# Expert weight streaming on the sync queue: how the six pieces of a pair's load are paced and which semaphores count them

A Trainium2 kernel in raw Bass, reviewed for correctness before it was run.

## The reference

~~~python
import jax
import jax.numpy as jnp
from jax import lax
import numpy as np
D_MODEL = 1024
BATCH = 1
SEQ = 128
DEPTH = 1
DEC_BATCH = 1
DEC_SEQ = 512
PAST_LEN = 128
GRID_W = 64
D_MIX = D_MODEL
C_CONV = D_MIX // 2
CONV_K = 31
N_HEADS = 4
D_NOPE = 128
D_ROPE = 64
D_V = 128
D_ATT = N_HEADS * D_V
Q_LORA = 384
KV_LORA = 256
IN_COLS = 2 * C_CONV + Q_LORA + KV_LORA + D_ROPE
SPLITS = (2 * C_CONV, 2 * C_CONV + Q_LORA, 2 * C_CONV + Q_LORA + KV_LORA)
N_GROUPS = 4
E_PER_GROUP = 8
N_EXPERTS = N_GROUPS * E_PER_GROUP
TOP_K = 2
D_EXPERT = 256
ROPE_BASE = 10000.0
EPS = 1e-6
Q_BLOCK = 128
ATT_SCALE = (D_NOPE + D_ROPE) ** -0.5
kernel_name = "hymba_conformer_mla_hiermoe_diffusion_step"
def _rmsnorm(x, g):
    xf = x.astype(jnp.float32)
    y = xf * lax.rsqrt(jnp.mean(xf * xf, axis=-1, keepdims=True) + EPS)
    return (y * g.astype(jnp.float32)).astype(x.dtype)
def _layernorm(x, g, b):
    xf = x.astype(jnp.float32)
    mu = jnp.mean(xf, axis=-1, keepdims=True)
    var = jnp.mean(jnp.square(xf - mu), axis=-1, keepdims=True)
    y = (xf - mu) * lax.rsqrt(var + EPS)
    return (y * g.astype(jnp.float32) + b.astype(jnp.float32)).astype(x.dtype)
def _adaln(cvec, w_ada, b_ada):
    m = jax.nn.silu(cvec) @ w_ada + b_ada
    return tuple(t[:, None, :] for t in jnp.split(m, 6, axis=-1))
def _modulate(x, g, shift, scale):
    return _rmsnorm(x, g) * (1.0 + scale) + shift
def _axial_tables(rows):
    row = jnp.repeat(jnp.arange(rows, dtype=jnp.float32), GRID_W)
    col = jnp.tile(jnp.arange(GRID_W, dtype=jnp.float32), rows)
    n_freq = D_ROPE // 4
    freqs = ROPE_BASE ** (-jnp.arange(n_freq, dtype=jnp.float32) / n_freq)
    ang_r = (row[:, None] * freqs)[:, None, :]
    ang_c = (col[:, None] * freqs)[:, None, :]
    return (jnp.cos(ang_r), jnp.sin(ang_r), jnp.cos(ang_c), jnp.sin(ang_c))
def _rot_half(x, cos, sin):
    x1, x2 = jnp.split(x, 2, axis=-1)
    cos = cos.astype(x.dtype)
    sin = sin.astype(x.dtype)
    return jnp.concatenate([x1 * cos - x2 * sin, x2 * cos + x1 * sin], axis=-1)
def _rope2d(x, tabs):
    cos_r, sin_r, cos_c, sin_c = tabs
    xr, xc = jnp.split(x, 2, axis=-1)
    return jnp.concatenate([_rot_half(xr, cos_r, sin_r), _rot_half(xc, cos_c, sin_c)], axis=-1)
def _conformer_conv(u, w_dw, b_dw, ln_g, ln_b):
    a, g = jnp.split(u, 2, axis=-1)
    h = a * jax.nn.sigmoid(g)
    h = lax.conv_general_dilated(
        h, w_dw[:, None, :].astype(h.dtype), window_strides=(1,),
        padding=[(CONV_K // 2, CONV_K // 2)],
        dimension_numbers=("NWC", "WIO", "NWC"), feature_group_count=C_CONV)
    h = h + b_dw
    return jax.nn.silu(_layernorm(h, ln_g, ln_b))
def _mla_queries(u_q, q_norm_g, w_uq):
    b, t, _ = u_q.shape
    q = (_rmsnorm(u_q, q_norm_g) @ w_uq).reshape(b, t, N_HEADS, D_NOPE + D_ROPE)
    return q[..., :D_NOPE], q[..., D_NOPE:]
def _mla_decompress(ckv, w_ukv):
    b, s, _ = ckv.shape
    kv = (ckv @ w_ukv).reshape(b, s, N_HEADS, D_NOPE + D_V)
    return kv[..., :D_NOPE], kv[..., D_NOPE:]
def _mla_attend(q_nope, q_rope, k_nope, k_rope, v):
    b, t = q_nope.shape[0], q_nope.shape[1]
    nb = t // Q_BLOCK
    qn = q_nope.reshape(b, nb, Q_BLOCK, N_HEADS, D_NOPE).transpose(1, 0, 2, 3, 4)
    qr = q_rope.reshape(b, nb, Q_BLOCK, N_HEADS, D_ROPE).transpose(1, 0, 2, 3, 4)
    def block(args):
        qn_b, qr_b = args
        s = (jnp.einsum('bqhd,bkhd->bhqk', qn_b, k_nope)
             + jnp.einsum('bqhr,bkr->bhqk', qr_b, k_rope))
        p = jax.nn.softmax(s.astype(jnp.float32) * ATT_SCALE, axis=-1).astype(v.dtype)
        return jnp.einsum('bhqk,bkhd->bqhd', p, v)
    o = lax.map(block, (qn, qr))
    return o.transpose(1, 0, 2, 3, 4).reshape(b, t, D_ATT)
def _token_mix(h, w_in, w_dw, b_dw, ln_g, ln_b, q_norm_g, kv_norm_g, w_uq, w_ukv, w_out,
               tabs, ctx_ckv, ctx_krope):
    u = h @ w_in
    u_conv, u_q, u_kv, u_kr = jnp.split(u, SPLITS, axis=-1)
    conv_out = _conformer_conv(u_conv, w_dw, b_dw, ln_g, ln_b)
    q_nope, q_rope = _mla_queries(u_q, q_norm_g, w_uq)
    ckv = _rmsnorm(u_kv, kv_norm_g)
    k_rope = u_kr
    if tabs is None:
        ckv_keys, kr_keys = ckv, k_rope
    else:
        q_rope = _rope2d(q_rope, tabs)
        k_rope = _rope2d(k_rope[:, :, None, :], tabs)[:, :, 0]
        ckv_keys = jnp.concatenate([ctx_ckv.astype(ckv.dtype), ckv], axis=1)
        kr_keys = jnp.concatenate([ctx_krope.astype(k_rope.dtype), k_rope], axis=1)
    k_nope, v = _mla_decompress(ckv_keys, w_ukv)
    att = _mla_attend(q_nope, q_rope, k_nope, kr_keys, v)
    out = jnp.concatenate([conv_out, att], axis=-1) @ w_out
    return out, ckv, k_rope
def _hier_moe(h, w_rg, b_rg, w_re, b_re, w_gate, w_up, w_down):
    b, t, d = h.shape
    xt = h.reshape(-1, d)
    g_prob = jax.nn.softmax((xt @ w_rg).astype(jnp.float32) + b_rg.astype(jnp.float32), axis=-1)
    g_top, g_idx = lax.top_k(g_prob, 1)
    e_logits = ((xt @ w_re).astype(jnp.float32) + b_re.astype(jnp.float32)).reshape(-1, N_GROUPS, E_PER_GROUP)
    e_sel = jnp.take_along_axis(e_logits, g_idx[:, :, None], axis=1)[:, 0]
    e_top, e_idx = lax.top_k(jax.nn.softmax(e_sel, axis=-1), TOP_K)
    e_w = e_top / jnp.sum(e_top, axis=-1, keepdims=True) * g_top
    expert_id = g_idx * E_PER_GROUP + e_idx
    gates = jnp.sum(jax.nn.one_hot(expert_id, N_EXPERTS, dtype=jnp.float32) * e_w[..., None], axis=1)
    gates = gates.astype(xt.dtype)
    out = jnp.zeros_like(xt)
    for e in range(N_EXPERTS):
        he = jax.nn.silu(xt @ w_gate[e]) * (xt @ w_up[e])
        out = out + gates[:, e:e + 1] * (he @ w_down[e])
    return out.reshape(b, t, d)
def setup_inputs(seed: int = 0) -> dict:
    key = jax.random.key(seed)
    ks = jax.random.split(key, 32)
    f = jnp.float32
    L, D = DEPTH, D_MODEL
    def nrm(k, shape, scale):
        return jax.random.normal(k, shape, f) * scale
    return {
        "x_prompt": nrm(ks[0], (BATCH, SEQ, D), 1.0),
        "x_sample": nrm(ks[1], (DEC_BATCH, DEC_SEQ, D), 1.0),
        "cache_ckv": nrm(ks[2], (DEC_BATCH, L, PAST_LEN, KV_LORA), 1.0),
        "cache_krope": nrm(ks[3], (DEC_BATCH, L, PAST_LEN, D_ROPE), 1.0),
        "c": nrm(ks[4], (DEC_BATCH, D), 1.0),
        "c_ctx": nrm(ks[5], (D,), 1.0),
        "w_ada": nrm(ks[6], (L, D, 6 * D), 0.5 * D ** -0.5),
        "b_ada": nrm(ks[7], (L, 6 * D), 0.02),
        "g_pre1": 1.0 + nrm(ks[8], (L, D), 0.05),
        "g_post1": 1.0 + nrm(ks[9], (L, D), 0.05),
        "g_pre2": 1.0 + nrm(ks[10], (L, D), 0.05),
        "g_post2": 1.0 + nrm(ks[11], (L, D), 0.05),
        "w_in": nrm(ks[12], (L, D, IN_COLS), D ** -0.5),
        "w_dw": nrm(ks[13], (L, CONV_K, C_CONV), CONV_K ** -0.5),
        "b_dw": nrm(ks[14], (L, C_CONV), 0.02),
        "conv_ln_g": 1.0 + nrm(ks[15], (L, C_CONV), 0.05),
        "conv_ln_b": nrm(ks[16], (L, C_CONV), 0.02),
        "q_norm_g": 1.0 + nrm(ks[17], (L, Q_LORA), 0.05),
        "kv_norm_g": 1.0 + nrm(ks[18], (L, KV_LORA), 0.05),
        "w_uq": nrm(ks[19], (L, Q_LORA, N_HEADS * (D_NOPE + D_ROPE)), Q_LORA ** -0.5),
        "w_ukv": nrm(ks[20], (L, KV_LORA, N_HEADS * (D_NOPE + D_V)), KV_LORA ** -0.5),
        "w_out": nrm(ks[21], (L, D_MIX, D), D_MIX ** -0.5),
        "w_rg": nrm(ks[22], (L, D, N_GROUPS), D ** -0.5),
        "b_rg": nrm(ks[23], (L, N_GROUPS), 0.01),
        "w_re": nrm(ks[24], (L, D, N_EXPERTS), D ** -0.5),
        "b_re": nrm(ks[25], (L, N_EXPERTS), 0.01),
        "w_gate": nrm(ks[26], (L, N_EXPERTS, D, D_EXPERT), D ** -0.5),
        "w_up": nrm(ks[27], (L, N_EXPERTS, D, D_EXPERT), D ** -0.5),
        "w_down": nrm(ks[28], (L, N_EXPERTS, D_EXPERT, D), D_EXPERT ** -0.5),
    }
def reference(x_prompt, x_sample, cache_ckv, cache_krope, c, c_ctx, w_ada, b_ada,
              g_pre1, g_post1, g_pre2, g_post2, w_in, w_dw, b_dw, conv_ln_g, conv_ln_b,
              q_norm_g, kv_norm_g, w_uq, w_ukv, w_out, w_rg, b_rg, w_re, b_re,
              w_gate, w_up, w_down):
    rows = x_sample.shape[1] // GRID_W
    tabs = _axial_tables(rows)
    xp, xs = x_prompt, x_sample
    new_ckv, new_krope = [], []
    for l in range(DEPTH):
        mix_w = (w_in[l], w_dw[l], b_dw[l], conv_ln_g[l], conv_ln_b[l], q_norm_g[l],
                 kv_norm_g[l], w_uq[l], w_ukv[l], w_out[l])
        moe_w = (w_rg[l], b_rg[l], w_re[l], b_re[l], w_gate[l], w_up[l], w_down[l])
        sh1, sc1, gt1, sh2, sc2, gt2 = _adaln(c_ctx[None, :], w_ada[l], b_ada[l])
        h = _modulate(xp, g_pre1[l], sh1, sc1)
        out, ckv, krope = _token_mix(h, *mix_w, None, None, None)
        xp = xp + gt1 * _rmsnorm(out, g_post1[l])
        h = _modulate(xp, g_pre2[l], sh2, sc2)
        xp = xp + gt2 * _rmsnorm(_hier_moe(h, *moe_w), g_post2[l])
        new_ckv.append(ckv)
        new_krope.append(krope)
        sh1, sc1, gt1, sh2, sc2, gt2 = _adaln(c, w_ada[l], b_ada[l])
        h = _modulate(xs, g_pre1[l], sh1, sc1)
        out, _, _ = _token_mix(h, *mix_w, tabs, cache_ckv[:, l], cache_krope[:, l])
        xs = xs + gt1 * _rmsnorm(out, g_post1[l])
        h = _modulate(xs, g_pre2[l], sh2, sc2)
        xs = xs + gt2 * _rmsnorm(_hier_moe(h, *moe_w), g_post2[l])
    state_ckv = jnp.stack(new_ckv, axis=1)
    state_krope = jnp.stack(new_krope, axis=1)
    return (xp, xs, state_ckv, state_krope)
_drawn_inputs = setup_inputs
def setup_inputs(seed=0):
    import zlib
    import numpy as np
    out = dict(_drawn_inputs(seed))
    spreads = {}
    factors = {'g_post2': 3.971, 'q_norm_g': 4.838, 'b_re': 3.15}
    for name, (base, spread) in spreads.items():
        noise = np.random.default_rng([zlib.crc32(name.encode()), seed]).standard_normal(out[name].shape)
        drawn = base * np.exp(spread * noise) if base else spread * noise
        out[name] = jnp.asarray(drawn.astype(out[name].dtype))
    for name, factor in factors.items():
        out[name] = (out[name] * factor).astype(out[name].dtype)
    return out
~~~

## The kernel before

This version failed with a semaphore race:

~~~text
SemaphoreRace: SP (I-110) waits for semaphore $191 w00 >= 16, which can be met by SP (I-107) (incremented it to 16) and also by SP (I-108) (incremented it to 32): on hardware the wait may pass after either.
~~~

Parts that the change does not touch are left out, as marked.

~~~python
from contextlib import ExitStack
import numpy as np
import concourse.bass as bass
from concourse import mybir
F32 = mybir.dt.float32
BF16 = mybir.dt.bfloat16
I32 = mybir.dt.int32
ALU = mybir.AluOpType
ACT = mybir.ActivationFunctionType
AX = mybir.AxisListType
P = 128
D = 1024
KD = D // P
TP, TS, PAST = 128, 512, 128
T = TP + TS
NT = T // P
NKEY = TP + PAST + TS
KT = NKEY // P
C = 512
CM = C // P
TAPS = 31
HALF = TAPS // 2
H, DN, DR, DV = 4, 128, 64, 128
QL, KVL = 384, 256
QM, KM = QL // P, KVL // P
QKR = QL + KVL + DR
SCALE = float(DN + DR) ** -0.5
EPS = 1e-6
G, EG, E = 4, 8, 32
FE = 256
KF = FE // P
ROWS = 64
ROUNDS = T // ROWS
PAIRS = E // 2
PAD = 4096
LOOPED = (PAIRS - 6) // 2
PADW = HALF + TP + HALF + TS + HALF
CONVW = PADW - 2 * HALF
SAMP0 = TP + HALF
CHUNK = 512
NCH = 6 * D // CHUNK
ADA = [(0, 4), (4, 2), (6, 2), (8, 2), (10, 2)]
RING = 3
UNITS = H * NT
C_ID, C_DUP, C_TRI, C_CS, C_RANK, C_IDB, C_TOK, C_EPS = 0, 128, 256, 384, 1024, 1060, 1092, 1102
C_N = 1103
# ... lines 47 to 68 left out
LN_AT = {16: "lnm", 18: "lnv"}
POST = ["P0", "P1", "P2", "ht0", "P3", "rt0", "ht1", "P4", "rl0", "rt1", "ht2", "rl1", "rt2", "ht3", "rl2", "rt3",
# ... lines 71 to 89 left out
def hybrid_layer(nc, i, outs):
# ... lines 91 to 93 left out
    with ExitStack() as ctx:
        def sb(name, shape, dt=F32):
            return ctx.enter_context(nc.sbuf_tensor(name, shape, dt))
        def sem(name):
            return ctx.enter_context(nc.semaphore(name))
        def dram(name, shape, dt=F32):
            return nc.dram_tensor(name, shape, dt, kind="Internal").ap()
# ... lines 101 to 118 left out
        R1, W, HM, QW, CQ = (arena[:, sum(sizes[:n]):sum(sizes[:n + 1])] for n in range(5))
        ones = sb("ones", [P, P])
        onesb = sb("onesb", [P, P], BF16)
        trib = sb("trib", [P, P], BF16)
        cT = sb("cT", [P, 2, KD])
        csT = sb("csT", [P, KD, 32])
        wr = sb("wr", [P, KD, G + E])
        rbias = sb("rbias", [G + E, 1])
        modT = sb("modT", [P, 4, 4, 2])
        stat = sb("stat", [P, 8, NT])
        vecT = sb("vecT", [P, 17])
        wdw = sb("wdw", [P, CM * TAPS])
        amax = sb("amax", [P, 2, UNITS])
        asum = sb("asum", [P, 2, UNITS])
        wsel = sb("wsel", [P, 2, NT])
        slot_i = sb("slot_i", [P, 2, NT], I32)
        tok_i = sb("tok_i", [P, 2, NT], I32)
        ids = sb("ids", [P, ROUNDS, PAIRS], I32)
        idg = sb("idg", [P, ROUNDS, PAIRS], I32)
        idx = sb("idx", [P, 6], I32)
        extra = sb("extra", [1, 2 * PAIRS], I32)
        idx_r = sb("idx_r", [P, 2 * NT], I32)
        x_rg = sb("x_rg", [P, KD, G])[:]
        x_re = sb("x_re", [P, KD, E])[:]
        ident = cst[:, C_ID:C_ID + P]
        dup = cst[:, C_DUP:C_DUP + P]
        CS = cst[:, C_CS:C_CS + T]
        eps = cst[:, C_EPS:C_EPS + 1]
        wC = part(W, 0, KD, 2 * C)
        wQ = part(W, KD * 2 * C, KD, QKR)
        acc = part(W, 0, CM, CONVW)
        o = CM * CONVW
        sq = part(W, o, 5, T)
        rB = part(W, o + 5 * T, 2, T)
        wkr = part(W, o + 7 * T, KD, P)
        assert o + 7 * T + KD * P <= KD * 2 * C
        wo = part(W, o, KD, D)
        ring = part(R1, 0, RING, KD, CHUNK)
        qn = part(R1, 0, H, T)
        qr = part(R1, 2560, H, T)
        kn = part(R1, 5120, H, NKEY)
        kr = part(R1, 8192, NKEY)
        vv = part(R1, 8960, KT, H * DV)
        wuq = part(QW, 0, QM, H * (DN + DR))
        wukv = part(QW, 2304, KM, H * (DN + DV))
        wqr = part(QW, 4352, QM * H, P)
        gg1 = part(QW, 0, 2, D)
        a2 = part(QW, 2048, 2, D)
        h2T = [part(QW, 4096, KD, P), part(W, CM * CONVW + KD * D, KD, P)]
        wdrow = QW[0:TAPS, 4352:4352 + C]
        vrow = QW[0:17, 4352 + C:4352 + C + P]
        hT = part(HM, 0, KD, T)
        mixT = hT
        xn = part(CQ, 0, NT, D)
        rows = part(CQ, NT * D, NCH, P)
        grow = part(CQ, NT * D + NCH * P, 8, P)
        hc = part(CQ, 0, CM, PADW)
        o = CM * PADW
        sg = part(CQ, o, 2, T)
        qa = part(CQ, o, QM, T)
        ck = part(CQ, o + QM * T, KM, NKEY)
        tk = part(CQ, o + QM * T + KM * NKEY, T)
        ckr = part(CQ, o + QM * T + KM * NKEY + T, P)
        cckv = part(CQ, o + QM * T + KM * NKEY + T + P, KVL)
        sto = part(CQ, o + QM * T + KM * NKEY + T + P + KVL, KVL + DR)
        assert o + QM * T + KM * NKEY + T + P + 2 * KVL + DR <= 7936
        pr = part(CQ, o, 2, T)
        pT = part(CQ, o + 2 * T, 5, TS)
        pTp = part(CQ, o + 2 * T + 5 * TS, P)
        lsq = part(HM, 0, CM, T)
        mB = part(QW, 5120, CONVW)
        sB = part(CQ, 2048, CONVW)
        b2 = part(CQ, 0, 2, D)
        po = part(CQ, o, 2, D)
        h2 = part(CQ, o + 2 * D, 2, D)
        lg = CQ[0:G + E, o + 4 * D:o + 4 * D + P]
        assert o + 4 * D + P <= 7936
        L = part(CQ, o + 4 * D + P, NT, G + E)
        rt = part(CQ, o, 12, NT * E)
        rt_e = rt[:, 11, 0:NT * (G + 1)].rearrange("p (t g) -> p t g", g=G + 1)
        maskb = sb("maskb", [P, NT, E], BF16)
        SLOT = 2 * 3 * KD * FE
        slots = [part(arena, n * SLOT, 2, 3, KD * FE) for n in range(3)]
        xg = part(CQ, 0, 2, D)
        xT = part(CQ, 2048, 2, KD, P)
        he = part(CQ, 4096, 2, FE)
        heT = part(CQ, 4096 + 2 * FE, 2, KF, P)
        ys = part(CQ, 5120, 2, D)
        gg2 = part(arena, SLOT, 2, D)
        yg = part(arena, SLOT + 2 * D, 2, NT, D)
        yo = part(arena, 2 * SLOT, 2, D)
        yjunk = part(arena, 2 * SLOT + 2 * D, D)
        ps = ctx.enter_context(nc.psum_tensor("ps", [P, 8, 512], F32))
        def pp(name):
            s = place[name][0]
            return ps[:, 2 * s:2 * s + 2, :].rearrange("p a b -> p (a b)")
        filled = [sem(f"filled{s}") for s in range(4)]
        drained = [sem(f"drained{s}") for s in range(4)]
        x_in = [sem(f"x_in{b}") for b in range(NT)]
        cst_in, cvec_in, vec_in, brow_in = sem("cst_in"), sem("cvec_in"), sem("vec_in"), sem("brow_in")
        ada_in = [sem(f"ada_in{s}") for s in range(RING)]
        ada_used = sem("ada_used")
        wc_in, wq_in, wuq_in, wukv_in = [sem(f"wc_in{m}") for m in range(CM)], sem("wq_in"), sem("wuq_in"), sem("wukv_in")
        cache_in, wr_in, wo_in = sem("cache_in"), sem("wr_in"), sem("wo_in")
        zeroed, cs_ready, wr_ready, small_ready = sem("zeroed"), sem("cs_ready"), sem("wr_ready"), sem("small_ready")
        ss_ready, var_ready, sd_ready, xn_ready = sem("ss_ready"), sem("var_ready"), sem("sd_ready"), sem("xn_ready")
        rows_ready, ada_st = sem("rows_ready"), [sem(f"ada_st{n}") for n in range(5)]
        hT_act, hT_dve = sem("hT_act"), sem("hT_dve")
        hc_zero, sg_ready = sem("hc_zero"), sem("sg_ready")
        wkr_ready, wqr_ready = sem("wkr_ready"), sem("wqr_ready")
        sq_ready, qn_ready, ckn_ready = sem("sq_ready"), sem("qn_ready"), sem("ckn_ready")
        cachekv_ready, state_out = sem("cachekv_ready"), sem("state_out")
        proj_act, proj_dve = sem("proj_act"), sem("proj_dve")
        max_ready, p_ready = sem("max_ready"), sem("p_ready")
        conv_n, cen_ready, lsq_ready, lnn_ready, mixc_ready = (
            sem("conv_n"), sem("cen_ready"), sem("lsq_ready"), sem("lnn_ready"), sem("mixc_ready"))
        gg1_in, a2_in, b2_in, gg2_in = sem("gg1_in"), sem("a2_in"), sem("b2_in"), sem("gg2_in")
        pss, pvar, psd, x1_ready, xss, xvar, xsd, h2m_ready = (
            sem("pss"), sem("pvar"), sem("psd"), sem("x1_ready"), sem("xss"), sem("xvar"), sem("xsd"), sem("h2m_ready"))
        h2_ready, h2_last = sem("h2_ready"), sem("h2_last")
        h2_st = [sem("h2_st0"), sem("h2_st1")]
        rgmax, rexp, mask_ready, idx_ready, cnt_ready, wsel_ready = sem("rgmax"), sem("rexp"), sem("mask_ready"), sem("idx_ready"), sem("cnt_ready"), sem("wsel_ready")
        ids_pad, ids_st, ids_in, more_in = sem("ids_pad"), sem("ids_st"), sem("ids_in"), sem("more_in")
        w_in_s = [[sem(f"w{s}{j}") for j in range(2)] for s in range(3)]
        w_used = sem("w_used")
        xg_in = [sem("xg_in0"), sem("xg_in1")]
        e_tr, e_xT, e_gu, e_silu, e_h, e_ht, e_hT, e_y, e_ys = (sem(n) for n in (
            "e_tr", "e_xT", "e_gu", "e_silu", "e_h", "e_ht", "e_hT", "e_y", "e_ys"))
        y_st = [sem("y_st0"), sem("y_st1")]
        r_dma, r_xg, r_tr, r_xT, r_gu, r_silu, r_h, r_ht, r_hT, r_y, r_ys, r_st = (sem(n) for n in (
            "r_dma", "r_xg", "r_tr", "r_xT", "r_gu", "r_silu", "r_h", "r_ht", "r_hT", "r_y", "r_ys", "r_st"))
        r_pair = sem("r_pair")
        yg_in, f_first, f_norm, f_mix, f_ss, f_var, f_sd, f_out, out_st = ([sem(f"yg_in{b}") for b in range(NT)], sem("f_first"), sem("f_norm"), sem("f_mix"), sem("f_ss"),
                                                          sem("f_var"), sem("f_sd"), [sem("f_out0"), sem("f_out1")], sem("out_st"))
        def begin(pe, name):
            s, use = place[name]
            if use:
                pe.wait_ge(drained[s], use)
        def done(ins, name):
            return ins.then_inc(filled[place[name][0]], 1)
        def landed(eng, name):
            s, use = place[name]
            eng.wait_ge(filled[s], use + 1)
        def free(ins, name):
            return ins.then_inc(drained[place[name][0]], 1)
        def emptied(eng, name):
            s, use = place[name]
            eng.wait_ge(drained[s], use + 1)
        def next_pair(pair):
            return pair if isinstance(pair, int) and pair == PAIRS - 1 else pair + 1
        def wait_from(eng, one, n):
            if not isinstance(n, int) or n > 0:
                eng.wait_ge(one, n)
        w_in_v = i["w_in"][0].rearrange("(k p) n -> p k n", p=P)
        ada_v = i["w_ada"][0].rearrange("(p k) (c n) -> c p k n", k=KD, n=CHUNK)
        ada_flat = ada_d.rearrange("v n j c -> v (n j c)")
        def bcast(v, vec):
            return ada_flat[v:v + 1, vec * D:(vec + 1) * D].broadcast_to([P, D])
        block = ctx.enter_context(nc.Block())
        @block.sync
        def _(sp):
            def ada_chunk(n):
                if n >= RING:
                    sp.wait_ge(ada_used, n - RING + 1)
                sp.dma_start(ring[:, n % RING], ada_v[n]).then_inc(ada_in[n % RING], 16)
            ada_chunk(0)
            for b in range(NT):
                src = i["x_prompt"][0] if b == 0 else i["x_sample"][0, (b - 1) * P:b * P, :]
                sp.dma_start(x[:, b, :], src).then_inc(x_in[b], 16)
            for n in range(1, 4):
                ada_chunk(n)
            for m in range(CM):
                for a in (C + m * P, m * P):
                    sp.dma_start(wC[:, :, a:a + P], w_in_v[:, :, a:a + P]).then_inc(wc_in[m], 16)
            sp.dma_start(wQ, w_in_v[:, :, 2 * C:]).then_inc(wq_in, 16)
            for n in range(4, 7):
                ada_chunk(n)
            sp.dma_start(wuq, i["w_uq"][0].rearrange("(k p) n -> p k n", p=P)).then_inc(wuq_in, 16)
            sp.dma_start(wukv, i["w_ukv"][0].rearrange("(k p) n -> p k n", p=P)).then_inc(wukv_in, 16)
            for n in range(7, NCH):
                ada_chunk(n)
            emptied(sp, "kr")
            landed(sp, "stkv")
            sp.wait_ge(qn_ready, 1)
            sp.wait_ge(ckn_ready, 1)
            sp.dma_start(wo, i["w_out"][0].rearrange("(k p) n -> p k n", p=P)).then_inc(wo_in, 16)
            landed(sp, "v5")
            sp.wait_ge(ada_st[1], 32)
            sp.wait_ge(ada_st[3], 32)
            for v in range(2):
                sp.dma_start(gg1[:, v, :], bcast(v, 2)).then_inc(gg1_in, 16)
                sp.dma_start(a2[:, v, :], bcast(v, 4)).then_inc(a2_in, 16)
            sp.wait_ge(conv_n, CM * TAPS)
            sp.wait_ge(ada_st[2], 32)
            for v in range(2):
                sp.dma_start(b2[:, v, :], bcast(v, 3)).then_inc(b2_in, 16)
            def load_pair(pair, s, earlier, before=None):
                for piece in range(6):
                    j, n = divmod(piece, 3)
                    if piece >= 2:
                        sp.wait_ge(w_in_s[s][(piece - 2) // 3], 48 * earlier + 16 * ((piece - 2) % 3 + 1))
                    elif before is not None:
                        sp.wait_ge(w_in_s[before[0]][1], 48 * before[1] - 16 * (1 - piece))
                    w, k = (("w_gate", KD), ("w_up", KD), ("w_down", KF))[n]
                    src = i[w][0][bass.ds(2 * pair + j, 1)].rearrange("e (p k) f -> p (e k f)", k=k)
                    sp.dma_start(slots[s][:, j, n, :], src).then_inc(w_in_s[s][j], 16)
            landed(sp, f"O{H - 1}")
            sp.wait_ge(ada_used, NCH)
            load_pair(0, 0, 0)
            for b in range(NT):
                if b < NT - 1:
                    sp.wait_ge(h2_ready, b + 1)
                else:
                    landed(sp, f"P{NT - 1}")
                    sp.wait_ge(mixc_ready, CM)
                    landed(sp, f"rt{NT - 2}")
                    load_pair(1, 1, 0)
                    sp.wait_ge(h2_last, 1)
                sp.dma_start(h2_d[b * P:(b + 1) * P, :], h2[:, b % 2, :]).then_inc(h2_st[b % 2], 16)
            landed(sp, f"rt{NT - 1}")
            load_pair(2, 2, 0, (1, 1))
            sp.wait_ge(w_used, 1)
            load_pair(PAIRS - 1, 0, 1, (2, 1))
            with sp.Fori(0, LOOPED) as turn2:
                for s in range(2):
                    pair = 2 * turn2 + 3 + s
                    sp.wait_ge(w_used, pair - 1)
                    load_pair(pair, 1 + s, turn2 + 1, (2 - s, turn2 + 1 + s))
            for pair in (PAIRS - 3, PAIRS - 2):
                sp.wait_ge(w_used, pair - 1)
                load_pair(pair, 2 - pair % 2, (pair - 1) // 2, (1 + pair % 2, pair // 2))
            sp.wait_ge(w_used, PAIRS - 2)
            sp.wait_ge(ada_st[4], 32)
            for v in range(2):
                sp.dma_start(gg2[:, v, :], bcast(v, 5)).then_inc(gg2_in, 16)
            for s in range(2):
                sp.wait_ge(y_st[s], 16 * PAIRS // 2)
            sp.wait_ge(r_pair, PAIRS)
            sp.wait_ge(w_used, PAIRS)
            for b in range(NT):
                for c in range(2):
                    sp.dma_start(yg[:, c, b, :], y_d[c * T + b * P:c * T + (b + 1) * P, :]).then_inc(yg_in[b], 16)
            for b in range(NT):
                last = b == NT - 1
                sp.wait_ge(f_out[last], 1 if last else b + 1)
                dst = y_prompt[0] if b == 0 else y_sample[0, (b - 1) * P:b * P, :]
                sp.dma_start(dst, x[:, b, :]).then_inc(out_st, 16)
            sp.wait_ge(out_st, 16 * NT)
            sp.wait_ge(state_out, 32)
        @block.gpsimd
        def _(gp):
            gp.memset(ones[:], 1.0)
            gp.memset(onesb[:], 1.0)
            gp.memset(csT[:], 0.0)
            gp.memset(ids[:], PAD)
            gp.memset(rows, 0.0)
            gp.memset(grow, 0.0).then_inc(zeroed, 1)
            gp.wait_ge(zeroed, 1)
            gp.dma_start(ids_d.rearrange("(p n) one -> p (n one)", p=P), ids[:].rearrange("p a b -> p (a b)")).then_inc(ids_pad, 16)
            bv = i["b_ada"][0].rearrange("(n j c) -> j n c", j=4, c=P)
            gains = (("g_pre1", 0), ("g_post1", 2), ("g_pre2", 4), ("g_post2", 6))
            for v in range(2):
                gp.dma_start(rows[v:v + 97:32], bv).then_inc(brow_in, 16)
                for name, at in gains:
                    gp.dma_start(grow[v:v + 97:32, at:at + 2], i[name][0].rearrange("(n j c) -> j n c", j=4, c=P)).then_inc(brow_in, 16)
            gp.wait_ge(cst_in, 16)
            gp.tensor_copy(trib[:], cst[:, C_TRI:C_TRI + P])
            gp.tensor_copy(tok_i[:].rearrange("p c t -> p (c t)"), cst[:, C_TOK:C_TOK + 2 * NT]).then_inc(small_ready, 1)
            def put_rows(n):
                gp.wait_ge(rows_ready, n + 1)
                a, c = ADA[n]
                for v in range(2):
                    gp.dma_start(ada_d[v, a:a + c].rearrange("n j c -> j n c"), rows[v:v + 97:32, a:a + c]).then_inc(ada_st[n], 16)
            landed(gp, "tr7")
            for a, n in ((0, HALF), (HALF + TP, HALF), (PADW - HALF, HALF)):
                last = gp.memset(hc[:, :, a:a + n], 0.0)
            last.then_inc(hc_zero, 1)
            gp.wait_ge(wr_in, 64)
            gp.tensor_copy(wr[:, :, 0:G], x_rg)
            gp.tensor_copy(wr[:, :, G:], x_re).then_inc(wr_ready, 1)
            for n in range(1, 3):
                put_rows(n)
            landed(gp, "a3")
            gp.wait_ge(wq_in, 16)
            krw = wQ[:, :, QL + KVL:]
            gp.tensor_copy(wkr[:, :, 0:DR], krw)
            for half in range(2):
                dst = wkr[:, :, DR:].rearrange("p k (b h c) -> p k b h c", b=2, h=2)[:, :, :, half, :]
                src = krw.rearrange("p k (b h c) -> p k b h c", b=2, h=2)[:, :, :, 1 - half, :]
                last = gp.tensor_copy(dst, src)
            last.then_inc(wkr_ready, 1)
            gp.wait_ge(wuq_in, 16)
            qrw = wuq.rearrange("p k (h c) -> p (k h) c", h=H)[:, :, DN:]
            gp.tensor_copy(wqr[:, :, 0:DR], qrw)
            for half in range(2):
                dst = wqr[:, :, DR:].rearrange("p k (b h c) -> p k b h c", b=2, h=2)[:, :, :, half, :]
                src = qrw.rearrange("p k (b h c) -> p k b h c", b=2, h=2)[:, :, :, 1 - half, :]
                last = gp.tensor_copy(dst, src)
            last.then_inc(wqr_ready, 1)
            for n in range(3, 5):
                put_rows(n)
            for n in range(1, 5):
                gp.wait_ge(ada_st[n], 32)
            for n in range(2):
                gp.dma_start(ckr[:, n * DR:(n + 1) * DR], i["cache_krope"][0, 0]).then_inc(cache_in, 16)
            gp.dma_start(cckv, i["cache_ckv"][0, 0]).then_inc(cache_in, 16)
            gp.wait_ge(b2_in, 32)
            for b in range(NT - 1):
                gp.wait_ge(h2m_ready, b + 1)
                gp.tensor_tensor(h2[:, b % 2, :], h2[:, b % 2, :], b2[:, min(b, 1), :], ALU.add).then_inc(h2_ready, 1)
            gp.wait_ge(idx_ready, 1)
            gp.wait_ge(ids_pad, 16)
            for b in range(NT):
                for c in range(2):
                    gp.indirect_dma_start(ids_d, bass.IndirectOffsetOnAxis(slot_i[:, c, b:b + 1], 0),
                                          tok_i[:, c, b:b + 1], None).then_inc(ids_st, 16)
            gp.wait_ge(ids_st, 16 * 2 * NT)
            ids_v = ids_d.rearrange("(r p q) one -> p r (q one)", r=ROUNDS, q=PAIRS)
            gp.dma_start(ids[:, 0:1], ids_v[:, 0:1]).then_inc(ids_in, 16)
            gp.dma_start(ids[:, 1:], ids_v[:, 1:]).then_inc(more_in, 16)
            def token_rows(a, b):
                gp.tensor_scalar(idg[:, a:b], ids[:, a:b], float(T), float(T), ALU.is_ge, ALU.mult)
                gp.drain()
                gp.tensor_tensor(idg[:, a:b], ids[:, a:b], idg[:, a:b], ALU.subtract)
                gp.drain()
            flat_ids, flat_idg = (t[:].rearrange("p a b -> p (a b)") for t in (ids, idg))
            def gather(dst, at, n, inc):
                gp.tensor_copy(idx[:, n:n + 1], flat_idg[:, bass.ds(at, 1)])
                gp.drain()
                gp.indirect_dma_start(dst, None, h2_d, bass.IndirectOffsetOnAxis(idx[:, n:n + 1], 0),
                                      bounds_check=T - 1, oob_is_err=False).then_inc(inc, 16)
            def scatter(src, at, n, inc):
                gp.tensor_copy(idx[:, n:n + 1], flat_ids[:, bass.ds(at, 1)])
                gp.drain()
                gp.indirect_dma_start(y_d, bass.IndirectOffsetOnAxis(idx[:, n:n + 1], 0), src, None,
                                      bounds_check=2 * T - 1, oob_is_err=False).then_inc(inc, 16)
            gp.wait_ge(ids_in, 16)
            token_rows(0, 1)
            gp.wait_ge(h2_st[0], 16 * 3)
            gp.wait_ge(h2_st[1], 16 * 2)
            gp.wait_ge(cnt_ready, 1)
            for s in range(2):
                gather(xg[:, s, :], s, s, xg_in[s])
            gp.wait_ge(more_in, 16)
            token_rows(1, ROUNDS)
            gp.sem_inc(r_st, 1)
            def expert_pair(pair, s, stored, ahead=True):
                if ahead:
                    gp.wait_ge(e_tr, pair + 1)
                    gather(xg[:, s, :], pair + 2, s, xg_in[s])
                gp.wait_ge(e_ys, pair + 1)
                wait_from(gp, y_st[s], stored)
                scatter(ys[:, s, :], pair, 2 + s, y_st[s])
                n = gp.value_load(extra[0:1, bass.ds(pair, 1)], min_val=0, max_val=ROUNDS - 1)
                with gp.If(n > 0):
                    before = gp.value_load(extra[0:1, bass.ds(pair + PAIRS, 1)], min_val=0, max_val=PAIRS * (ROUNDS - 1))
                    with gp.Fori(1, n + 1) as r:
                        at = gp.snap(before + r)
                        gp.wait_ge(e_tr, next_pair(pair) + 1)
                        gp.wait_ge(r_st, at)
                        gather(xg[:, 1 - s, :], r * PAIRS + pair, 4, r_dma)
                        gp.drain().then_inc(r_xg, 1)
                        gp.wait_ge(r_ys, at + 1)
                        scatter(ys[:, s, :], r * PAIRS + pair, 5, r_dma)
                        gp.drain().then_inc(r_st, 1)
                gp.sem_inc(r_pair, 1)
            for pair in range(3):
                expert_pair(pair, pair % 2, 16 * (pair // 2))
            with gp.Fori(0, LOOPED) as turn2:
                for s in range(2):
                    expert_pair(2 * turn2 + 3 + s, 1 - s, 16 * turn2 + 16 * (1 + s))
            for pair in range(PAIRS - 3, PAIRS):
                expert_pair(pair, pair % 2, 16 * (pair // 2), ahead=pair + 2 < PAIRS)
            for b in range(NT - 1):
                gp.wait_ge(f_norm, b + 1)
                gp.tensor_tensor(x[:, b, :], x[:, b, :], yo[:, b % 2, :], ALU.add).then_inc(f_out[0], 1)
        def rms(act, name, n, scale):
            landed(act, name)
            act.activation(rB[:, n, TP:], pp(name)[:, 0:TS], ACT.Sqrt, bias=eps, scale=scale)
            free(act.activation(rB[:, n, 0:TP], pp(name)[:, 512:512 + TP], ACT.Sqrt, bias=eps, scale=scale), name)
        def shift1(k, v):
            return modT[:, k // 4, k % 4, v:v + 1]
        def scale1(k, v):
            return modT[:, 2 + k // 4, k % 4, v:v + 1]
        @block.scalar
        def _(act):
            act.dma_start(cst[:], i["consts"]).then_inc(cst_in, 16)
            act.dma_start(cT[:, 0, :], i["c_ctx"].rearrange("(p k) -> p k", k=KD)).then_inc(cvec_in, 16)
            act.dma_start(cT[:, 1, :], i["c"][0].rearrange("(p k) -> p k", k=KD)).then_inc(cvec_in, 16)
            act.dma_start(wdrow, i["w_dw"][0]).then_inc(vec_in, 16)
            at = 0
            for name in ("b_dw", "conv_ln_g", "conv_ln_b", "q_norm_g", "kv_norm_g"):
                n = i[name].shape[1] // P
                act.dma_start(vrow[at:at + n], i[name][0].rearrange("(m p) -> m p", p=P)).then_inc(vec_in, 16)
                at += n
            act.wait_ge(cvec_in, 32)
            act.wait_ge(zeroed, 1)
            for v in range(2):
                last = act.activation(csT[:, :, v], cT[:, v, :], ACT.Silu)
            last.then_inc(cs_ready, 1)
            for b in range(NT):
                act.wait_ge(x_in[b], 16)
                act.activation(xn[:, b, :], x[:, b, :], ACT.Square, accum_out=stat[:, 0, b:b + 1]).then_inc(ss_ready, 1)
            act.wait_ge(var_ready, 1)
            act.activation(stat[:, 2, :], stat[:, 1, :], ACT.Sqrt).then_inc(sd_ready, 1)
            act.dma_start(rbias[0:G], i["b_rg"][0].rearrange("(e one) -> e one", one=1)).then_inc(wr_in, 16)
# ... lines 525 to 613 left out
            for u in range(UNITS + 1):
# ... lines 615 to 621 left out
                if u >= 1:
# ... lines 623 to 627 left out
                    if n % NT < 4:
                        q = n % NT
                        src = pp(name)[:, 0:T].rearrange("p (t q) -> p t q", q=P)
                        free(act.activation(pT[:, :, q * P:(q + 1) * P], src, ACT.Copy), name)
                    else:
                        free(act.activation(pTp, pp(name)[:, 0:P], ACT.Copy), name)
# ... lines 634 to 668 left out
            def expert_pair(pair, s, last=False):
# ... lines 670 to 677 left out
                with act.If(n > 0):
                    before = act.value_load(extra[0:1, bass.ds(pair + PAIRS, 1)], min_val=0, max_val=PAIRS * (ROUNDS - 1))
                    with act.Fori(1, n + 1) as r:
                        at = act.snap(before + r)
                        act.wait_ge(r_tr, at)
                        columns_out(xT[:, s], ps[:, 6:8, :], D).then_inc(r_xT, 1)
# ... lines 684 to 709 left out
        def _(dve):
# ... lines 711 to 761 left out
            def conv(n):
                for _ in range(min(n, len(todo))):
                    at, (m, tap) = todo.pop(0)
                    w = wdw[:, m * TAPS + tap:m * TAPS + tap + 1]
                    src = hc[:, m, tap:tap + CONVW]
                    if tap == 0:
                        ins = dve.tensor_scalar(acc[:, m, :], src, w, vecT[:, m:m + 1], ALU.mult, ALU.add)
                    else:
                        dve.wait_ge(conv_n, at - 1)
                        ins = dve.scalar_tensor_tensor(acc[:, m, :], src, w, acc[:, m, :], ALU.mult, ALU.add)
                    ins.then_inc(conv_n, 1)
            conv(50)
# ... lines 774 to 940 left out
            def expert_pair(pair, s, stored):
# ... lines 942 to 949 left out
                with dve.If(n > 0):
                    before = dve.value_load(extra[0:1, bass.ds(pair + PAIRS, 1)], min_val=0, max_val=PAIRS * (ROUNDS - 1))
                    with dve.Fori(1, n + 1) as r:
                        at = dve.snap(before + r)
                        dve.wait_ge(r_silu, at)
                        dve.tensor_tensor(he[:, s, :], he[:, s, :], ps[:, s, FE:2 * FE], ALU.mult).then_inc(r_h, 1)
# ... lines 956 to 989 left out
        def _(pe):
# ... lines 991 to 1042 left out
            pe.wait_ge(wq_in, 16)
            def square_sum(name, first, count, width, src):
                begin(pe, name)
                for n in range(first, first + count):
                    mm(pp(name)[:, 0:TS], ones[:], src(n, 1), start=n == first, stop=n == first + count - 1)
                    last = mm(pp(name)[:, 512:512 + TP], ones[:], src(n, 0), start=n == first, stop=n == first + count - 1)
                done(last, name)
            def sq_part(n, sample):
# ... lines 1051 to 1173 left out
            for s in range(4):
                n = sum(1 for name in order if place[name][0] == s)
                pe.wait_ge(drained[s], n)
            def rows_to_columns(src, inc):
                for k in range(KD):
                    last = turn(ps[:, 6 + k // 4, (k % 4) * P:(k % 4 + 1) * P], src[:, k::KD])
                last.then_inc(inc, 1)
            def gate_up(s, w, src, inc):
                for k in range(KD):
                    for j in range(2):
                        a = j * ROWS
                        last = mm(ps[a:a + ROWS, s, :], src[:, k, a:a + ROWS], slots[w][:, j, 0:2, k * FE:(k + 1) * FE], start=k == 0, stop=k == KD - 1)
                last.then_inc(inc, 1)
            def hidden_to_columns(s, src, inc):
                for k in range(KF):
                    last = turn(ps[:, s, k * P:(k + 1) * P], src[:, k::KF])
                last.then_inc(inc, 1)
            def down(s, w, src, inc):
                for k in range(KF):
                    for half in range(2):
                        for j in range(2):
                            a = j * ROWS
                            last = mm(ps[a:a + ROWS, 2 + 2 * s + half, :], src[:, k, a:a + ROWS],
                                      slots[w][:, j, 2, k * D + half * 512:k * D + (half + 1) * 512], start=k == 0, stop=k == KF - 1)
                last.then_inc(inc, 1)
            def expert_pair(pair, s, w, loaded, gathered, last=False):
                for j in range(2):
                    pe.wait_ge(w_in_s[w][j], loaded)
                pe.wait_ge(e_xT, pair + 1)
                gate_up(s, w, xT[:, s], e_gu)
# ... lines 1204 to 1212 left out
                with pe.If(n > 0):
                    before = pe.value_load(extra[0:1, bass.ds(pair + PAIRS, 1)], min_val=0, max_val=PAIRS * (ROUNDS - 1))
                    with pe.Fori(1, n + 1) as r:
                        at = pe.snap(before + r)
                        pe.wait_ge(r_xg, at)
                        pe.wait_ge(e_xT, next_pair(pair) + 1)
# ... lines 1219 to 1240 left out
_INS = ["x_prompt", "x_sample", "cache_ckv", "cache_krope", "c", "c_ctx", "w_ada", "b_ada", "g_pre1", "g_post1",
        "g_pre2", "g_post2", "w_in", "w_dw", "b_dw", "conv_ln_g", "conv_ln_b", "q_norm_g", "kv_norm_g", "w_uq",
        "w_ukv", "w_out", "w_rg", "b_rg", "w_re", "b_re", "w_gate", "w_up", "w_down"]
_OUTS = [(1, TP, D), (1, TS, D), (1, 1, TP, KVL), (1, 1, TP, DR)]
def kernel(**inputs):
# ... lines 1246 to 1252 left out
    for name, a in arrays.items():
        ins[name[3:]] = nc.dram_tensor(name, a.shape, F32, kind="ExternalInput").ap()
    outs = [nc.dram_tensor(f"out_{n}", shape, F32, kind="ExternalOutput").ap() for n, shape in enumerate(_OUTS)]
# ... lines 1256 to 1259 left out
~~~

## The change

Each pair of experts needs six weight DMAs (gate, up and down for two experts) into one of three SBUF slots. The sync engine keeps about two of these DMAs in flight, so that a load does not flood the DMA rings. Pieces alternate between the slot's two semaphores, and each piece waits for the piece two before it on its own semaphore. The first two pieces of most loads wait for both semaphores of an earlier slot to reach their full count, and the tensor engine still waits for both semaphores before it uses a slot.

~~~diff
--- before.py
+++ after.py
@@ -315,14 +315,14 @@
             def load_pair(pair, s, earlier, before=None):
                 for piece in range(6):
                     j, n = divmod(piece, 3)
                     if piece >= 2:
-                        sp.wait_ge(w_in_s[s][(piece - 2) // 3], 48 * earlier + 16 * ((piece - 2) % 3 + 1))
+                        sp.wait_ge(w_in_s[s][piece % 2], 48 * earlier + 16 * (piece // 2))
                     elif before is not None:
-                        sp.wait_ge(w_in_s[before[0]][1], 48 * before[1] - 16 * (1 - piece))
+                        sp.wait_ge(w_in_s[before[0]][piece % 2], 48 * before[1])
                     w, k = (("w_gate", KD), ("w_up", KD), ("w_down", KF))[n]
                     src = i[w][0][bass.ds(2 * pair + j, 1)].rearrange("e (p k) f -> p (e k f)", k=k)
-                    sp.dma_start(slots[s][:, j, n, :], src).then_inc(w_in_s[s][j], 16)
+                    sp.dma_start(slots[s][:, j, n, :], src).then_inc(w_in_s[s][piece % 2], 16)
             landed(sp, f"O{H - 1}")
             sp.wait_ge(ada_used, NCH)
             load_pair(0, 0, 0)
             for b in range(NT):
~~~

## The check

The check is the build for the chip, then a run in the instruction-level simulator with its race detector on. The run must end, and the outputs must be finite and agree with the reference within bounds. The ways it can end:

A. it passes
B. a data race: two accesses to the same memory (SBUF, PSUM or DRAM) that nothing orders, a PSUM bank conflict among them
C. a semaphore race: a wait that different increments can meet, or an increment or clear that is not ordered with a wait and can change what the wait sees
D. deadlock or hang: instructions wait on each other for ever, whether the build finds the cycle, the simulator stops, or the run times out
E. NaN or inf turns up in an output or on the way
F. wrong values: finite, but they differ from the reference by more than the check allows
G. a read of memory that was never written or still holds another tile's data, or an access out of bounds
H. the build refuses the kernel: no space, an operand or instruction that the hardware rules do not allow, or a check of the builder such as low-precision accumulation
I. the chip stops the program with an error

## The review, before the run

**The fault being repaired.** Pieces 0 and 1 were both in flight on `w_in_s[s][0]`, and piece 2 waited for 16. Either DMA could meet that wait. The Trainium skill's DMA page asks for one semaphore per in-flight transfer for this reason.

**Pacing inside one load.**
- `then_inc(w_in_s[s][piece % 2], 16)` puts pieces 0, 2, 4 on semaphore 0 and pieces 1, 3, 5 on semaphore 1.
- With base 48·earlier, the wait `48 * earlier + 16 * (piece // 2)` is base+16 for pieces 2 and 3, and base+32 for pieces 4 and 5.
- Piece 2 is issued only after piece 0 landed, and piece 4 only after pieces 0 and 2. Semaphore 1 behaves the same way.
- Each semaphore therefore has at most one DMA in flight, and only one increment can meet each wait. Each gains 48 per load.

**Consumers.** PE runs `for j in range(2): pe.wait_ge(w_in_s[w][j], loaded)` before `gate_up`. A semaphore no longer stands for one expert, but PE waits for both, so all six pieces have landed. The 48-per-load total is unchanged, so `loaded` still fits.

**`earlier` over all trips** (PAIRS 16, LOOPED 5).
- Slot 0 takes pair 0 (0) and pair 15 (1).
- Slot 1 takes pair 1 (0), then pairs 3, 5, 7, 9, 11 with `turn2 + 1` = 1..5, then pair 13 with (13−1)//2 = 6.
- Slot 2 takes pair 2 (0), then pairs 4..12 with 1..5, then pair 14 with 13//2 = 6.
- All match the number of loads already made into that slot.

**`before` over all trips.**
- Pair 2 waits on slot 1 at 48, and pair 15 on slot 2 at 48.
- In the loop, s=0 waits on slot 2 at 48·(turn2+1), and s=1 on slot 1 at 48·(turn2+2).
- Pair 13 waits on slot 2 at 48·6, and pair 14 on slot 1 at 48·7.
- Every target is the exact total issued to that slot's semaphore so far, so it is reachable and met only by the last piece on that semaphore.
- Pair 3 names slot 2 although pair 15 was issued in between. That wait is already met, so a few more DMAs may overlap, but on other semaphores and in another slot.
- Pair 1 passes no `before`, but uses its own semaphores.

**Slot reuse.** `sp.wait_ge(w_used, pair - 1)` precedes a load into the slot of pair−2, and `w_used >= 1` precedes pair 15 into slot 0. PE had waited for both full counts first, so new increments are ordered after its waits, and memory is not overwritten early. The lines that increment `w_used` are hidden, but untouched.

**First loads over old arena data.**
- Slot 0 covers R1 and waits for `O{H-1}` and `ada_used` at NCH.
- Slot 1 covers `acc`, `wo` and `h2T[1]`. It waits for the last P, `mixc_ready` and rt3, the last odd tile.
- Slot 2 covers HM and most of QW, and waits for rt4.
- `gg2` lands in slot 1 after `w_used` 14, when pair 13 is done. `yg` follows `w_used` 16.

**Deadlock.** The new waits depend only on DMAs that SP has already issued. SP blocks inside `load_pair(1, ...)` before the last h2 store, but those DMAs finish without that store.

**Build.** The waits in the loop remain `48 * expr` plus a constant, a form the earlier version already built. Shapes, layouts and numerics are unchanged.

**Least trust.** The earlier run stopped in the first weight load, so that run checked little of the work that follows it, including routing, the expert rounds, and the overflow path with `gp.drain().then_inc(r_xg, 1)` after an indirect DMA. A second fault there would only show now. The visible counts (`h2_st` 48/32, `y_st` 128, `yg_in` 32) are full totals and look sound.

Chances: A 0.79, B 0.05, C 0.07, D 0.03, E 0.005, F 0.03, G 0.01, H 0.01, I 0.005.

Forecast: A

## The result

The version passed the check.

## Why

The two runs differ in three lines of `load_pair`. The earlier one stopped with a semaphore race on `w00`, and this one passed. What the change does to the counting therefore decides the case.

**What raced before.** All three pieces of expert 0 incremented `w_in_s[s][0]`. Pieces 0 and 1 of pair 0 had no wait between them, so both could be in flight when piece 2 waited for 16. The message names exactly this: `w00 >= 16` "can be met by" two DMAs. A count of 16 did not say that piece 0 had landed.

**Why one increment now meets each wait.** Pieces alternate through `.then_inc(w_in_s[s][piece % 2], 16)`, and from piece 2 on each waits for the piece two before it, on the same semaphore: `48 * earlier + 16 * (piece // 2)`.
- For pair 0, semaphore 0 is waited on at 16 before piece 2 and at 32 before piece 4. Semaphore 1 is waited on at 16 and 32 before pieces 3 and 5.
- Two DMAs of one load may still be in flight, but on different semaphores.
- Had the waits been changed and the increment left on `[j]`, pieces 0 and 1 would still share semaphore 0, and the race would remain. Had the target been one step higher, piece 2 would wait for 32 on a semaphore that only piece 2 itself could bring there, a hang. Neither was run.

**Why the totals still fit.** Each semaphore still gains 48 per load. `earlier` equals the loads already made into the slot: for slot 1, pair 1 uses 0, pairs 3 to 11 use 1 to 5, and pair 13 uses 6.

**Why the consumer is still safe.** A semaphore now covers pieces of both experts: semaphore 0 counts gate 0, down 0 and up 1. PE waits on both before it starts: `for j in range(2): pe.wait_ge(w_in_s[w][j], loaded)`. When semaphore 0 reaches its total, piece 1 has landed too, because SP waits for it before it issues piece 3, but piece 5 may not have. A PE that waited on semaphore 0 alone could have read expert 1's down weights too early. Not run.

**Why a new load does not disturb an old wait.** `sp.wait_ge(w_used, pair - 1)` comes before a load into the slot of pair − 2. If the unchanged `w_used` increments follow PE's use of the slot, PE's wait on the old total is past before the counts rise again.

**Hand-over between slots.** The targets `48 * before[1]` equal full totals: pair 13 waits for 288 on slot 2 after six loads, and pair 14 for 336 on slot 1 after seven.

**What the evidence does not settle.** The change to the `before` line may not have been needed. With the new increments, the old form would wait on semaphore 1 at the counts left by pieces 3 and 5, and each of those has one source. That mixture was not run. The pass also does not show whether any expert went past 64 rows, so the bodies under `If(n > 0)` may not have run.

## On a chip

The alternation leaves at most one DMA in flight per semaphore, which is what the Trainium skill's page on DMA bandwidth and descriptors asks for, so this pacing should carry over; that is an inference, since no chip run is shown. The overflow rounds stay open: the visible lines signal `r_xg` from `gp.drain()` after an indirect DMA, and nothing shown says whether a drain also waits for that DMA's data on the chip.

## The review in hindsight

The forecast was right. The step that decided it was working the two semaphores through piece by piece and concluding that "Each semaphore therefore has at most one DMA in flight, and only one increment can meet each wait." It then counted `earlier` and `before` over every load, and checked that PE waits for both semaphores although neither stands for one expert any longer. With its check of slot reuse, that covered the main ways the repair could have failed in its own area.

Its place of least trust, the work after the first load and the overflow rounds, was a fair choice. The pass covers what ran there, but does not show that the overflow bodies were entered.

## What to carry to other kernels

When several DMAs may be in flight at once and a wait is meant for one of them, give each its own semaphore, and check that such a wait can be met by only that one; the earlier run failed where two shared one, and the run with alternating semaphores passed. When increments are regrouped, recount the totals per use of the buffer, and look again at every consumer, because a semaphore may no longer stand for the data it used to. A race report names the place where that run stopped, so read other waits of the same pattern in that code as well.
